# A change to a kernel

A Trainium2 kernel in Tile for eight cores. Each change is traced through the code before it is run; then its result is given, and at the end why.

## The inputs

From the reference program:

~~~python
D_MODEL = 1024
BATCH = 1
SEQ = 256
DEPTH = 2
HEAD_DIM = 64
N_HEADS = D_MODEL // HEAD_DIM
H_DSA = N_HEADS // 2
H_FOX = N_HEADS - H_DSA
D_LATENT = D_MODEL // 8
H_IDX = 8
D_IDX = 64
TOPK_MAX = 256
Q_BLOCK = 128
D_FF = ((8 * D_MODEL // 3 + 127) // 128) * 128
N_BUCKETS = 32
MAX_DISTANCE = 128
EPS = 1e-6
NEG = -1e30
kernel_name = 'hybrid_dsa_fox_macaron'
_drawn_inputs = setup_float32
def setup_float32(seed: int = 0) -> dict:
    key = jax.random.key(0)
    ks = jax.random.split(key, 20)
    in_width = H_DSA * HEAD_DIM + D_LATENT + H_IDX * D_IDX + D_IDX + H_IDX + 3 * H_FOX * HEAD_DIM + H_FOX
    f32 = jnp.float32
    def nrm(k, shape, fan_in):
        return jax.random.normal(k, shape, f32) * (fan_in ** -0.5)
    def gain(k, shape):
        return 1.0 + 0.05 * jax.random.normal(k, shape, f32)
    return {
        'x': jax.random.normal(ks[0], (BATCH, SEQ, D_MODEL), f32),
        'ffn1_norm': gain(ks[1], (DEPTH, D_MODEL)),
        'ffn1_gate': nrm(ks[2], (DEPTH, D_MODEL, D_FF), D_MODEL),
        'ffn1_up': nrm(ks[3], (DEPTH, D_MODEL, D_FF), D_MODEL),
        'ffn1_down': nrm(ks[4], (DEPTH, D_FF, D_MODEL), D_FF),
        'mix_norm': gain(ks[5], (DEPTH, D_MODEL)),
        'w_in': nrm(ks[6], (DEPTH, D_MODEL, in_width), D_MODEL),
        'b_forget': 2.0 + 3.0 * jax.random.uniform(ks[7], (DEPTH, H_FOX), f32),
        'ckv_norm': gain(ks[8], (DEPTH, D_LATENT)),
        'w_uk': nrm(ks[9], (DEPTH, D_LATENT, H_DSA, HEAD_DIM), D_LATENT),
        'w_uv': nrm(ks[10], (DEPTH, D_LATENT, H_DSA, HEAD_DIM), D_LATENT),
        'w_out': nrm(ks[11], (DEPTH, D_MODEL, D_MODEL), D_MODEL),
        'ffn2_norm': gain(ks[12], (DEPTH, D_MODEL)),
        'ffn2_gate': nrm(ks[13], (DEPTH, D_MODEL, D_FF), D_MODEL),
        'ffn2_up': nrm(ks[14], (DEPTH, D_MODEL, D_FF), D_MODEL),
        'ffn2_down': nrm(ks[15], (DEPTH, D_FF, D_MODEL), D_FF),
        'rel_bias': 0.5 * jax.random.normal(ks[16], (N_BUCKETS, H_DSA), f32),
        'final_norm': gain(ks[17], (D_MODEL,)),
    }
def setup_float32(seed=0):
    import zlib
    import numpy as np
    out = dict(_drawn_inputs(seed))
    spreads = {}
    factors = {}
    for name, (base, spread) in spreads.items():
        noise = np.random.default_rng([zlib.crc32(name.encode()), seed]).standard_normal(out[name].shape)
        drawn = base * np.exp(spread * noise) if base else spread * noise
        out[name] = __import__('jax').numpy.asarray(drawn.astype(out[name].dtype))
    for name, factor in factors.items():
        out[name] = (out[name] * factor).astype(out[name].dtype)
    return out
def setup_inputs():
    return {k: jnp.asarray(v).astype(jnp.bfloat16) for k, v in setup_float32(0).items()}
~~~

## The kernel

This version passes the check below. Lines that stand in the diff are not repeated here, as marked.

~~~python
# ... lines 1 to 3 stand in the diff
import concourse.bass as bass
from concourse import mybir
dt = mybir.dt
ALU = mybir.AluOpType
ACT = mybir.ActivationFunctionType
AX = mybir.AxisListType
BF, F32 = dt.bfloat16, dt.float32
NCORE = 8
D = 1024
S = 256
L = 2
FF = 2816
FC = FF // NCORE
KC = D // 128
EPS = 1e-6
NEG = -1e30
TAKEN = -3e38
TOPK = 64
GROUPS = [list(range(NCORE))]
def input_shard_spec():
    ax = ("core_a", "core_b", "hbm")
    return {
        "ffn1_gate": (None, None, ax),
        "ffn1_up": (None, None, ax),
        "ffn1_down": (None, ax, None),
        "ffn2_gate": (None, None, ax),
        "ffn2_up": (None, None, ax),
        "ffn2_down": (None, ax, None),
    }
def _bucket(dist):
    n = np.maximum(dist, 0)
    nf = np.maximum(n, 1).astype(np.float32)
    large = 16 + (np.log(nf / np.float32(16)) / np.float32(math.log(128 / 16)) * np.float32(16)).astype(np.int32)
    return np.where(n < 16, n, np.minimum(large, 31))
def _tables():
    bf = ml_dtypes.bfloat16
    c128 = np.zeros((128, 512), np.float32)
    c128[:, 0:128] = np.eye(128)
    c128[:, 128:256] = 1.0
    q, s = np.arange(128)[:, None], np.arange(128)[None, :]
    c128[:, 256:384] = np.where(s <= q, 0.0, NEG)
    c128[0:16, 384:512] = np.repeat(np.eye(16), 8, axis=1)
    row = np.arange(128)
    par, qr, pair = row // 64, row % 64 // 4, row % 4
    f32 = np.zeros((128, 144), np.float32)
    f32[row, qr] = 1.0
    f32[2 * pair + par, 16 + row] = 1.0
    j = np.arange(384)
    onehot = np.zeros((33, 384), np.float32)
    past = j <= 255
    onehot[_bucket(255 - j)[past], j[past]] = 1.0
    onehot[32, ~past] = NEG
    t = 128 + 16 * np.arange(8)[:, None, None] + np.arange(16)[None, :, None]
    masks = np.where(np.arange(256)[None, None, :] <= t, 0.0, NEG).astype(np.float32)
    return c128.astype(bf), f32, onehot.astype(bf), masks
def kernel(tc, ins, outs):
    nc = tc.nc
    x, out = ins["x"], outs[0]
    pe, ve, ac, po, sy = nc.tensor, nc.vector, nc.scalar, nc.gpsimd, nc.sync
    t128, tf32, tone, tmask = _tables()
    c128_d = nc.inline_tensor(t128, name="c128")
    f32_d = nc.inline_tensor(tf32, name="cf32")
    one_d = nc.inline_tensor(tone, name="conehot")
    mask_d = nc.inline_tensor(tmask, name="cmask")
    pid = sy.partition_id()
    with (
        tc.sbuf_pool(name="const", bufs=1) as cp,
        tc.sbuf_pool(name="weights", bufs=1) as wp,
        tc.sbuf_pool(name="recv", bufs=1) as rp,
        tc.sbuf_pool(name="work", bufs=2) as kp,
        tc.psum_pool(name="psum", bufs=1) as pp,
    ):
        def ctile(shape, dtype, name, pool=cp):
# ... lines 77 to 89 stand in the diff
            ac.dma_start(out=graw[i * 16 : i * 16 + 16, :], in_=ins[n].rearrange("l (c p) -> (l c) p", p=128))
        ac.dma_start(out=graw[48:56, :], in_=ins["final_norm"].rearrange("(c p) -> c p", p=128))
        gains = ctile([128, 7, KC], F32, "gains")
        f32c = ctile([128, 144], F32, "f32c")
        ac.dma_start(out=f32c[:], in_=f32_d[:, :])
        sel, headsel = f32c[:, 0:16], f32c[0:8, 16:144]
        relw = ctile([33, 31 * 8], BF, "relw")
        po.memset(relw[:], 0.0)
        po.memset(relw[32:33, 120:128], 1.0)
        ac.dma_start(out=relw[0:32, 120:128], in_=ins["rel_bias"][:, :])
        negone, posone = ctile([1, 128], F32, "negone"), ctile([1, 128], F32, "posone")
        po.memset(negone[:], -1.0)
        po.memset(posone[:], 1.0)
        epsd, epsc = ctile([128, 1], F32, "epsd"), ctile([128, 1], F32, "epsc")
        po.memset(epsd[:], D * EPS)
        po.memset(epsc[:], 128 * EPS)
        ac.preload_act_table_set("natural_log_exp_and_others")
# ... lines 107 to 116 stand in the diff
            po.memset(G[:, KC * FC:], 0.0)
            po.memset(U[:, KC * FC:], 0.0)
            for k in range(0, KC, 4):
                for t, n in ((G, "gate"), (U, "up")):
                    load(
                        1077,
                        t[:, k * FC : (k + 4) * FC].rearrange("p (c f) -> p c f", c=4),
                        ins[f"ffn{which}_{n}"][l].rearrange("(c p) f -> p c f", p=128)[:, k : k + 4, :],
                    )
            dsrc = ins[f"ffn{which}_down"][l]
            load(795, Dn[:, 0, :], dsrc[0:128])
            load(795, Dn[:, 1, :], dsrc[128:256])
# ... lines 129 to 134 stand in the diff
                W[n] = ctile([128, KC, width], BF, f"W{n}{l}", wp)
            po.memset(W["c"][:, :, 0:64], 0.0)
            for k in range(0, KC, 4):
                load(1589, W["qi"][:, k : k + 4, :], w[:, k : k + 4, 640:1152])
            load(820, W["kw"][:], w[:, :, 1152:1224])
            load(728, W["a"][:, :, 0:64], w[:, :, bass.ds(pid * 64, 64)])
            load(728, W["a"][:, :, 64:128], w[:, :, bass.ds(1224 + pid * 64, 64)])
            load(448, W["c"][:, :, 0:1], w[:, :, bass.ds(2760 + pid, 1)])
            load(728, W["c"][:, :, 64:128], w[:, :, bass.ds(1736 + pid * 64, 64)])
            load(1456, W["g"][:, :, 0:128], w[:, :, 512:640])
            load(728, W["g"][:, :, 128:192], w[:, :, bass.ds(2248 + pid * 64, 64)])
            ukr = ctile([128, 128], BF, f"ukr{l}", wp)
            po.memset(ukr[:, 64:128], 0.0)
            load(91, ukr[:, 0:64], ins["w_uk"][l].rearrange("c h d -> c (h d)")[:, bass.ds(pid * 64, 64)])
            bfg = ctile([1, 1], BF, f"bf{l}", wp)
# ... lines 150 to 155 stand in the diff
            for i in range(2):
                for k in range(0, 8, 4):
                    load(
                        1589,
                        wo[64 * i : 64 * i + 64, k : k + 4],
# ... lines 161 to 170 stand in the diff
                ve.tensor_scalar(W["gc"][:], gc[:], math.sqrt(128.0), None, ALU.mult)
# ... lines 172 to 199 stand in the diff
            shared.append(t[:])
            return t
        AG = [rbuf([128, 8, 128], f"ag{X}") for X in range(2)]
        RS = [[rbuf([128, 8, 64], f"rs{X}{b}") for b in range(2)] for X in range(2)]
        QL = [[rbuf([128, 8, 16], f"ql{l}{X}") for X in range(2)] for l in range(L)]
        OB = [[rbuf([128, 8, 16], f"or{l}{X}") for X in range(2)] for l in range(L)]
        with tc.collective(replica_groups=GROUPS, shared_outs=shared, sems=2 * (1 + 9 * L)) as cc:
            free = list(cc.sems)
            def gather(dst, src):
                sem = free.pop()
                inc = cc.remote_dma_broadcast_einops(dst, src, remote_sem=sem, repeat="R p f -> S p R f")
                cc.wait_inc(sem, inc, acquire=[dst])
            def scatter(dst, src):
# ... lines 213 to 242 stand in the diff
                    return pe.matmul(
# ... lines 244 to 407 stand in the diff
                rc, lc = wk([128, 1], F32, "rc"), wk([128, 1], F32, "lc")
# ... lines 409 to 495 stand in the diff
                        kvs[l] = {
# ... lines 497 to 541 stand in the diff
~~~

## The check

Each version is built for the chip and then run in the instruction-level simulator with its race detector on. The run must end, and the outputs must be finite and agree with the reference within bounds. A version can fail by a data race, a semaphore race, a deadlock, NaN or inf, wrong values, a read of memory that it has not written, or a refusal by the build. The simulator fills memory that was never written with NaN and refuses most reads of bytes that still belong to an earlier tile. Tile gives a tile its slot at its first write; tiles of one tag take their slots in the order in which the code first writes them, while other ready work may be reordered; a deadlock over slots is found when the kernel is built.

## Change 1, to the kernel above

~~~diff
--- before.py
+++ after.py
@@ -1,3 +1,5 @@
+import heapq
+import itertools
 import math
 import ml_dtypes
 import numpy as np
@@ -77,13 +79,22 @@
             return pool.tile(shape, dtype, name=name, tag=name)
         def wk(shape, dtype, name, bufs=2):
             return kp.tile(shape, dtype, name=name, tag=name, bufs=bufs)
-        BUFS = {"gu": 3, "dn": 2, "m": 3}
-        def bank(tag, shape, dtype=F32):
-            return pp.tile(shape, dtype, name=tag, tag=tag, bufs=BUFS[tag])
+        free_banks = list(range(8))
+        in_use = {}
+        def bank(shape, dtype=F32):
+            i = free_banks.pop(0)
+            t = pp.tile(shape, dtype, name=f"bank{i}", tag=f"bank{i}", bufs=1)
+            in_use[id(t)] = (i, t)
+            return t
+        def release(*tiles):
+            for t in tiles:
+                free_banks.append(in_use.pop(id(t))[0])
         xo = ctile([16, 2, D], BF, "xo")
         sy.dma_start(out=xo[:], in_=x[0].rearrange("(two p) d -> p two d", two=2)[bass.ds(pid * 16, 16)])
         c128 = ctile([128, 512], BF, "c128")
         sy.dma_start(out=c128[:], in_=c128_d[:, :])
+        win = ctile([33, 272], BF, "win")
+        sy.dma_start(out=win[:], in_=one_d[:, bass.ds(112 - pid * 16, 272)])
         ident, ones, maskf, selT = c128[:, 0:128], c128[:, 128:256], c128[:, 256:384], c128[0:16, 384:512]
         graw = ctile([56, 128], BF, "graw")
         for i, n in enumerate(("ffn1_norm", "mix_norm", "ffn2_norm")):
@@ -107,10 +118,12 @@
         one8 = ctile([8, 1], F32, "one8")
         po.memset(one8[:], 1.0)
         chunks = []
+        part = [None]
         def load(ns, out_, in_):
             with nc.allow_non_contiguous_dma(reason="columns of a weight"):
-                chunks.append((ns, sy.dma_start(out=out_, in_=in_)))
+                chunks.append((ns, sy.dma_start(out=out_, in_=in_), part[0]))
         def load_ffn(l, which):
+            part[0] = (l, which)
             G = ctile([128, KC * FC + 32], BF, f"G{l}{which}", wp)
             U = ctile([128, KC * FC + 32], BF, f"U{l}{which}", wp)
             Dn = ctile([128, 3, D], BF, f"D{l}{which}", wp)
@@ -129,6 +142,7 @@
             load(596, Dn[0:96, 2, :], dsrc[256:352])
             return G, U, Dn
         def load_mix(l):
+            part[0] = (l, "proj")
             W = {}
             w = ins["w_in"][l].rearrange("(c p) f -> p c f", p=128)
             for n, width in (("qi", 512), ("kw", 72), ("a", 128), ("c", 128), ("g", 192)):
@@ -150,6 +164,7 @@
             load(10, bfg[:], ins["b_forget"][l : l + 1, bass.ds(pid, 1)])
             gc = ctile([128, 128], BF, f"gc{l}", wp)
             load(182, gc[:], ins["ckv_norm"][l : l + 1, :].to_broadcast([128, 128]))
+            part[0] = (l, "out")
             W["uv"] = ctile([128, 512], BF, f"uv{l}", wp)
             load(364, W["uv"][:], ins["w_uv"][l].rearrange("c h d -> c (h d)"))
             W["wo"] = wo = ctile([128, 8, D], BF, f"wo{l}", wp)
@@ -161,10 +176,11 @@
                         ins["w_out"][l][512 * i + 64 * k : 512 * i + 64 * k + 256].rearrange("(h d) f -> d h f", h=4),
                     )
             def finish():
-                pt = bank("m", [128, 128], BF)
+                pt = bank([128, 128], BF)
                 pe.transpose(pt[:], ukr[:], ident)
                 W["uk"] = ctile([128, 128], BF, f"uk{l}", wp)
                 ve.tensor_copy(W["uk"][0:64, :], pt[0:64, :])
+                release(pt)
                 W["bf"] = ctile([1, 1], F32, f"bff{l}", wp)
                 ve.tensor_copy(W["bf"][:], bfg[:])
                 W["gc"] = ctile([128, 128], F32, f"gcf{l}", wp)
@@ -172,28 +188,33 @@
             W["finish"] = finish
             return W
         weights = {(0, 1): load_ffn(0, 1)}
-        win = ctile([33, 272], BF, "win")
-        sy.dma_start(out=win[:], in_=one_d[:, bass.ds(112 - pid * 16, 272)])
+        upfront = len(chunks)
         masks = ctile([16, 256], F32, "masks")
         sy.dma_start(out=masks[:], in_=mask_d[bass.ds(pid, 1), :, :].squeeze(0))
         weights[0, "mix"] = load_mix(0)
-        upfront = len(chunks)
         weights[0, 2] = load_ffn(0, 2)
         weights[1, 1] = load_ffn(1, 1)
         weights[1, "mix"] = load_mix(1)
         weights[1, 2] = load_ffn(1, 2)
         queue = chunks[upfront:]
         def feed(inst, ns):
+            last_event[0] = inst
             while queue and ns > 0:
-                t, d = queue.pop(0)
-                ns -= t
-                tc.add_manual_dep(
-                    d.ins, inst.ins.name, mybir.DependencyInfo(mybir.DependencyClass.Sync, mybir.DependencyReason.DATA),
-                    reason="paced load",
-                )
-        pg_ = bank("m", [128, 56], BF)
+                ns -= queue[0][0]
+                after(inst)
+        def after(inst):
+            tc.add_manual_dep(
+                queue.pop(0)[1].ins, inst.ins.name,
+                mybir.DependencyInfo(mybir.DependencyClass.Sync, mybir.DependencyReason.DATA), reason="paced load",
+            )
+        last_event = [None]
+        def require(p):
+            while any(c[2] == p for c in queue):
+                after(last_event[0])
+        pg_ = bank([128, 56], BF)
         pe.transpose(pg_[:], graw[:], ident[0:56, 0:56])
         ve.tensor_scalar(gains[:].rearrange("p n c -> p (n c)"), pg_[:], 32.0, None, ALU.mult)
+        release(pg_)
         shared = []
         def rbuf(shape, name):
             t = ctile(shape, BF, name, rp)
@@ -213,30 +234,71 @@
                 sem = free.pop()
                 inc = cc.remote_dma_broadcast_einops(dst, src, remote_sem=sem, rearrange="R p S f -> S p R f")
                 cc.wait_inc(sem, inc, acquire=[dst])
-            def norm_gather(h, gain, X, squares=None):
-                sq = squares or wk([128, KC, 16], BF, "sq")
-                done = 4 if squares else 0
+            events, count, pe_free = [], itertools.count(), [0.0]
+            def spawn(thread, t):
+                heapq.heappush(events, (t, next(count), thread))
+            def run():
+                while events:
+                    t, _, thread = heapq.heappop(events)
+                    if t - pe_free[0] > 0.45 and free_banks:
+                        keep_warm(1)
+                        pe_free[0] = max(pe_free[0], t - 0.6) + 0.26
+                    nxt = next(thread, None)
+                    if nxt is not None:
+                        spawn(thread, nxt)
+            def busy(t, d):
+                pe_free[0] = max(pe_free[0], t) + d
+            def keep_warm(n):
+                w = bank([128, 512])
+                for _ in range(n):
+                    pe.matmul(w[:], ident, c128[:], start=True, stop=True)
+                release(w)
+            def norm_gather(h, gain, X, t, then, sq=None):
+                if sq is None:
+                    sq = wk([128, KC, 16], BF, "sq")
+                    done = 0
+                else:
+                    done = 4
+                yield t + 0.1
                 ac.activation(sq[:, done:], h[:, done:], ACT.Square)
                 hg = wk([128, KC, 16], F32, "hg")
                 ve.tensor_tensor(hg[:], h[:], gains[:, gain].unsqueeze(2).to_broadcast([128, KC, 16]), ALU.mult)
-                st = bank("m", [128, 16])
+                yield t + 0.4
+                st = bank([128, 16])
+                busy(t + 0.4, 0.2)
                 for c in range(KC):
                     pe.matmul(st[:], ones, sq[:, c, :], start=(c == 0), stop=(c == KC - 1))
+                yield t + 0.8
                 lg = wk([128, 16], F32, "lg")
                 ac.activation(lg[:], st[:], ACT.Ln, bias=epsd[:])
+                release(st)
                 rstd = wk([128, 16], F32, "rstd")
                 ac.activation(rstd[:], lg[:], ACT.Exp, scale=-0.5)
+                yield t + 1.3
                 hn = wk([128, KC, 16], BF, "hn", 4)
                 ve.tensor_tensor(hn[:], hg[:], rstd[:].unsqueeze(1).to_broadcast([128, KC, 16]), ALU.mult)
                 gather(AG[X][:], hn[:].rearrange("p c t -> p (c t)"))
-                return hn
+                then(hn, t + 3.0)
             def view(X):
                 return AG[X][:].rearrange("p r (c t) -> p r c t", c=KC)
-            def ffn(h, X, W, budget, gain, by_row=False):
+            def silu(gu, act, j, t):
+                yield t
+                n = 128 if j < 2 else 96
+                e = wk([128, 128], F32, "e", 4)
+                ac.activation(e[0:n], gu[0:n, 0, :], ACT.Exp, scale=-1.0)
+                ac.activation(e[0:n], e[0:n], ACT.Ln, bias=1.0)
+                ac.activation(e[0:n], e[0:n], ACT.Exp, scale=-1.0)
+                yield t + 0.95
+                ve.tensor_tensor(e[0:n], e[0:n], gu[0:n, 0, :], ALU.mult)
+                ve.tensor_tensor(act[0:n, j, :], e[0:n], gu[0:n, 1, :], ALU.mult)
+                release(gu)
+            def ffn(h, X, W, part_, budgets, gain, t, then, by_row=False):
                 G, U, Dn = W
+                if part_ in [c[2] for c in queue]:
+                    require(part_)
                 hv = view(X)
                 act = wk([128, 3, 128], BF, "act")
-                gu = [bank("gu", [128, 2, 128]) for _ in range(3)]
+                gu = [None] * 3
                 def project(j, i, c):
                     w = (G, U)[i]
                     o = c * FC + j * 128
@@ -244,164 +306,259 @@
                         gu[j][:, i, :], w[:, o : o + 128], hv[:, :, c, :],
                         start=(i == 0 and c == 0), stop=(c == KC - 1), skip_group_check=True,
                     )
-                def sigmoid(j):
-                    n = 128 if j < 2 else 96
-                    e = wk([128, 128], F32, "e", 6)
-                    ac.activation(e[0:n], gu[j][0:n, 0, :], ACT.Exp, scale=-1.0)
-                    ac.activation(e[0:n], e[0:n], ACT.Ln, bias=1.0)
-                    ac.activation(e[0:n], e[0:n], ACT.Exp, scale=-1.0)
-                    return e
-                def times(j, e, i, out_):
-                    n = 128 if j < 2 else 96
-                    ve.tensor_tensor(out_, e[0:n], gu[j][0:n, i, :], ALU.mult)
-                e = {}
-                steps = [(0, 0), (0, 1), (1, 0), (2, 0), (1, 1), (2, 1)]
                 if by_row:
+                    yield t
+                    gu = [bank([128, 2, 128]) for _ in range(3)]
                     for c in range(KC):
-                        for j, i in steps:
-                            project(j, i, c)
-                for k, (j, i) in enumerate(steps):
-                    if k in (2, 4):
-                        yield
-                    if not by_row:
-                        for c in range(KC):
-                            m = project(j, i, c)
+                        for j in range(3):
+                            m = project(j, 0, c)
+                            project(j, 1, c)
+                            if c == 0 and j == 0:
+                                feed(m, budgets[0])
+                    busy(t, 3.2)
+                    for j in range(3):
+                        spawn(silu(gu[j], act, j, t + 3.4 + 0.8 * j), t + 3.4 + 0.8 * j)
+                    d = t + 3.2
+                else:
+                    for j in range(3):
+                        yield t + 1.05 * j
+                        gu[j] = bank([128, 2, 128])
+                        for i in range(2):
+                            for c in range(KC):
+                                m = project(j, i, c)
+                            if j == 0 and i == 0:
+                                feed(m, budgets[0])
+                        busy(t + 1.05 * j, 1.05)
+                        spawn(silu(gu[j], act, j, t + 1.05 * j + 1.3), t + 1.05 * j + 1.25)
+                    d = t + 3.15
+                pd = [None] * 2
+                for k, at in enumerate((d, d + 0.6, d + 1.5)):
+                    yield at
+                    busy(at, 0.53)
+                    n = 128 if k < 2 else 96
+                    for b in range(2):
                         if k == 0:
-                            feed(m, budget)
-                    n = 128 if j < 2 else 96
-                    if i == 0:
-                        e[j] = sigmoid(j)
-                        times(j, e[j], 0, e[j][0:n])
-                    else:
-                        times(j, e[j], 1, act[0:n, j, :])
-                yield
-                for b in range(2):
-                    pd = bank("dn", [128, 4, 128])
-                    for k in range(3):
-                        n = 128 if k < 2 else 96
+                            pd[b] = bank([128, 4, 128])
                         for i in range(4):
                             c = b * 4 + i
-                            pe.matmul(
-                                pd[:, i, :], Dn[0:n, k, c * 128 : c * 128 + 128], act[0:n, k, :],
+                            m = pe.matmul(
+                                pd[b][:, i, :], Dn[0:n, k, c * 128 : c * 128 + 128], act[0:n, k, :],
                                 start=(k == 0 and i == 0), stop=(k == 2), skip_group_check=True,
                             )
+                feed(m, budgets[1])
+                for b in range(2):
+                    yield d + 2.0 + 0.3 * b
                     dn = wk([128, 8, 4, 16], BF, "dn", 3)
                     for i, eng in ((0, ac.copy), (2, ve.tensor_copy)):
-                        eng(dn[:].rearrange("p s c t -> p c s t")[:, i : i + 2], pd[:, i : i + 2, :].rearrange("p c (s t) -> p c s t", s=8))
+                        eng(dn[:].rearrange("p s c t -> p c s t")[:, i : i + 2], pd[b][:, i : i + 2, :].rearrange("p c (s t) -> p c s t", s=8))
+                    release(pd[b])
                     scatter(RS[X][b][:], dn[:].rearrange("p s c t -> p s (c t)"))
-                yield
                 hn = wk([128, KC, 16], F32, "h", 4)
                 sq = wk([128, KC, 16], BF, "sq")
+                at = d + 3.4
                 for b in range(2):
-                    ps = bank("m", [128, 64])
+                    yield at
+                    busy(at, 0.22)
+                    ps = bank([128, 64])
                     for r in range(8):
                         m = pe.matmul(ps[:], ident, RS[X][b][:, r, :], start=(r == 0), stop=(r == 7))
                         if r == 0 and b == 1:
-                            feed(m, budget)
+                            feed(m, budgets[2])
+                    at += 0.4
+                    yield at
                     part = slice(4 * b, 4 * b + 4)
                     ve.scalar_tensor_tensor(
                         hn[:, part].rearrange("p c t -> p (c t)"), ps[:], 0.5, h[:, part].rearrange("p c t -> p (c t)"), ALU.mult, ALU.add
                     )
+                    release(ps)
                     if b == 0:
                         ac.activation(sq[:, 0:4], hn[:, 0:4], ACT.Square)
-                        yield
-                hb = norm_gather(hn, gain, X, sq)
-                yield
-                return hn, hb
-            def softmax_t(pl, n, name, copy, pauses):
+                yield from norm_gather(hn, gain, X, at + 0.2, lambda hb, t: then(hn, hb, t), sq)
+            def softmax_t(pl, n, name, copy, t, out_):
+                s = n / 256
+                yield t
                 nm = wk([128, 1], F32, name + "nm")
                 ve.tensor_reduce(nm[:], pl[:, 0:n], AX.X, ALU.max, negate=True)
+                yield t + 0.2 + 0.27 * s
                 p = wk([128, 256], BF, name + "p")
                 sm = wk([128, 1], F32, name + "sm")
                 ac.activation(p[:, 0:n], pl[:, 0:n], ACT.Exp, bias=nm[:], accum_out=sm[:])
-                if pauses:
-                    yield
+                release(pl)
+                t += 0.65 + 0.48 * s
+                yield t
                 rs = wk([128, 1], F32, name + "rs")
                 ve.reciprocal(rs[:], sm[:])
                 pn = wk([128, 256], BF, name + "pn")
                 ve.tensor_scalar(pn[:, 0:n], p[:, 0:n], rs[:], None, ALU.mult)
-                pt = bank("m", [128, 256], BF)
+                yield t + 0.5
+                busy(t + 0.5, 0.13)
+                pt = bank([128, 256], BF)
                 for k in range(n // 128):
                     pe.transpose(pt[:, k * 128 : k * 128 + 128], pn[:, k * 128 : k * 128 + 128], ident)
-                ps = wk([128, 256], BF, name + "pt")
-                copy(ps[:, 0:n], pt[:, 0:n])
-                return ps
-            def mix(h, hn, W, kv, X, l, gain):
+                yield t + 0.85
+                copy(out_[:, 0:n], pt[:, 0:n])
+                release(pt)
+            def mix(h, hn, W, kv, X, l, gain, t, then):
                 n = 128 * (X + 1)
                 cols = slice(X * 128, X * 128 + 128)
                 hv = view(X)
                 tv = lambda a: a.rearrange("p (s t) -> p s t", s=8)
-                pq4 = bank("m", [128, 16, 4])
+                O = OB[l][X]
+                top, step, end = ((t + 2.95, 0.66, t + 8.9), (t + 3.3, 0.92, t + 11.4))[X]
+                yield t - 1.35
+                require((l, "proj"))
+                busy(t - 1.35, 1.2)
+                pq4 = bank([128, 16, 4])
                 for j in range(4):
                     for c in range(KC):
                         pe.matmul(pq4[:, :, j], W["qi"][:, c, 128 * j : 128 * j + 128], hn[:, c, :], start=(j == 0 and c == 0), stop=(c == KC - 1), skip_group_check=True)
-                pw8 = bank("m", [8, 16])
+                pw8 = bank([8, 16])
                 for c in range(KC):
                     pe.matmul(pw8[:], W["kw"][:, c, 64:72], hn[:, c, :], start=(c == 0), stop=(c == KC - 1))
+                yield t - 0.2
                 qi = wk([128, 64], BF, "qi")
                 ac.copy(qi[:], pq4[:].rearrange("p t j -> p (t j)"))
+                release(pq4)
+                yield t
                 z = wk([8, 128], F32, "z")
                 ve.tensor_tensor(
                     z[:].rearrange("p (a t j) -> p a t j", a=2, t=16), headsel.rearrange("p (a t j) -> p a t j", a=2, t=16),
                     pw8[:].unsqueeze(1).unsqueeze(3).to_broadcast([8, 2, 16, 4]), ALU.mult,
                 )
-                pw = bank("m", [128, 1])
-                pe.matmul(pw[:], z[:], one8[:], start=True, stop=True)
-                wcol = wk([128, 1], F32, "wcol")
-                ac.copy(wcol[:], pw[:])
-                yield
-                pk = bank("m", [72, 128])
+                release(pw8)
+                pk = bank([72, 128])
+                busy(t, 1.06)
                 for c in range(KC):
                     m = pe.matmul(pk[:], W["kw"][:, c, :], hv[:, :, c, :], start=(c == 0), stop=(c == KC - 1))
                     if c == 0:
                         feed(m, 2200)
+                pw = bank([128, 1])
+                pe.matmul(pw[:], z[:], one8[:], start=True, stop=True)
+                pa = bank([128, 128])
+                for c in range(KC):
+                    pe.matmul(pa[:], W["a"][:, c, :], hv[:, :, c, :], start=(c == 0), stop=(c == KC - 1))
+                yield t + 0.75
+                ac.copy(kv["ki"][64:128, cols], pk[0:64, :])
                 ve.tensor_copy(kv["ki"][0:64, cols], pk[0:64, :])
-                ac.copy(kv["ki"][64:128, cols], pk[0:64, :])
-                pa = bank("gu", [128, 128])
-                for c in range(KC):
-                    pe.matmul(pa[:], W["a"][:, c, :], hv[:, :, c, :], start=(c == 0), stop=(c == KC - 1))
-                prel = bank("m", [128, 256])
+                release(pk)
+                hc = wk([128, KC, 128], BF, "hc")
+                ve.tensor_copy(hc[:].rearrange("p c (r t) -> p c r t", r=8), hv.rearrange("p r c t -> p c r t"))
+                wcol = wk([128, 1], F32, "wcol")
+                ac.copy(wcol[:], pw[:])
+                release(pw)
+                yield t + 1.1
+                busy(t + 1.1, 0.26)
+                prel = bank([128, 256])
                 for a in range(2):
                     hp = slice(64 * a, 64 * a + 64)
                     pe.matmul(prel[hp, 0:n], qi[hp, :], kv["ki"][hp, 0:n], start=True, stop=True)
+                qa = wk([128, 128], BF, "qa")
+                ac.mul(qa[:], pa[:], 0.125)
+                release(pa)
+                yield t + 1.36
+                busy(t + 1.36, 0.53)
+                pc = bank([128, 128])
+                for c in range(KC):
+                    pe.matmul(pc[:], W["c"][:, c, :], hv[:, :, c, :], start=(c == 0), stop=(c == KC - 1))
+                yield t + 1.6
                 rw = wk([128, 256], F32, "rw")
                 ve.tensor_scalar(rw[:, 0:n], prel[:, 0:n], 0.0, wcol[:], ALU.max, ALU.mult)
-                hc = wk([128, KC, 128], BF, "hc")
-                ve.tensor_copy(hc[:].rearrange("p c (r t) -> p c r t", r=8), hv.rearrange("p r c t -> p c r t"))
-                qa = wk([128, 128], BF, "qa")
-                ac.mul(qa[:], pa[:], 0.125)
-                pc = bank("gu", [128, 128])
-                for c in range(KC):
-                    pe.matmul(pc[:], W["c"][:, c, :], hv[:, :, c, :], start=(c == 0), stop=(c == KC - 1))
-                psc = bank("m", [16, 256])
+                release(prel)
+                yield t + 1.9
+                busy(t + 1.9, 0.07)
+                pl = bank([128, 128])
+                pe.matmul(pl[:], W["uk"][0:64, :], qa[0:64, :], start=True, stop=True)
+                yield t + 2.0
+                busy(t + 2.0, 0.53)
+                psc = bank([16, 256])
                 pe.matmul(psc[:, 0:n], sel, rw[:, 0:n], start=True, stop=True)
+                spawn(own_head(pc, pl, qa, hc, hv, W, kv, X, l, t), t + 2.15)
+                yield top - 0.3
                 work = wk([16, 256], F32, "work")
                 ve.tensor_tensor(work[:, 0:n], psc[:, 0:n], masks[:, 256 - n : 256], ALU.add)
-                pl = bank("gu", [128, 128])
-                pe.matmul(pl[:], W["uk"][0:64, :], qa[0:64, :], start=True, stop=True)
+                release(psc)
+                m8 = wk([16, 8], F32, "m8")
+                for r in range(TOPK // 8):
+                    yield top + step * r
+                    ve.max(m8[:], work[:, 0:n])
+                    yield top + step * (r + 0.5)
+                    m = ve.match_replace(work[:, 0:n], m8[:], work[:, 0:n], TAKEN)
+                    if r % 2:
+                        feed(m, 1000)
+                yield end
+                mb = wk([16, 256], BF, "mb")
+                ve.tensor_scalar(mb[:, 0:n], work[:, 0:n], -2e38, NEG, ALU.is_gt, ALU.mult)
+                yield end + 0.02
+                busy(end, 0.4)
+                pq = bank([128, 256])
+                pe.matmul(pq[:, 0:n], qvs[l, X][:], kv["ct"][:, 0:n], start=True, stop=False)
+                pe.matmul(pq[:, 0:n], ident, bias[:, 256 - n : 256], start=False, stop=False)
+                pe.matmul(pq[:, 0:n], selT, mb[:, 0:n], start=False, stop=True)
+                pt = wk([128, 256], BF, "dpt")
+                yield from softmax_t(pq, n, "d", ve.tensor_copy, end + 0.6, pt)
+                t = end + (2.5 if X == 0 else 2.9)
+                yield t
+                busy(t, 0.13)
+                pol = bank([128, 128])
+                for k in range(X + 1):
+                    pe.matmul(pol[:], kv["c"][:, k, :], pt[:, k * 128 : k * 128 + 128], start=(k == 0), stop=(k == X))
+                yield t + 0.3
+                ol = wk([128, 128], BF, "ol")
+                ve.tensor_copy(ol[:], pol[:])
+                release(pol)
+                yield t + 0.6
+                require((l, "out"))
+                busy(t + 0.6, 0.25)
+                po_ = bank([64, 8, 16])
+                olv = ol[:].rearrange("c (t h) -> c h t", h=8)
+                for hh in range(8):
+                    pe.matmul(po_[:, hh, :], W["uv"][:, hh * 64 : hh * 64 + 64], olv[:, hh, :], start=True, stop=True)
+                yield t + 1.0
+                ve.tensor_copy(O[0:64], po_[:])
+                release(po_)
+                yield t + 1.35
+                busy(t + 1.35, 1.75)
+                pw_ = bank([128, KC, 16])
+                for hh in range(8):
+                    for c in range(KC):
+                        pe.matmul(
+                            pw_[:, c, :], W["wo"][:, hh, c * 128 : c * 128 + 128], O[:, hh, :],
+                            start=(hh == 0 and c == 0), stop=(hh == 7), skip_group_check=True,
+                        )
+                yield t + 3.25
+                out_ = wk([128, KC, 16], F32, "h", 4)
+                ve.tensor_tensor(out_[:], pw_[:], h[:], ALU.add)
+                release(pw_)
+                yield from norm_gather(out_, gain, X, t + 3.45, lambda hb, t: then(out_, hb, t))
+            def own_head(pc, pl, qa, hc, hv, W, kv, X, l, t):
+                n = 128 * (X + 1)
+                cols = slice(X * 128, X * 128 + 128)
+                tv = lambda a: a.rearrange("p (s t) -> p s t", s=8)
+                O = OB[l][X]
+                yield t + 2.15
                 QS = wk([128, 8, 16], BF, "QS")
                 ac.copy(QS[:], tv(pl[:]))
+                release(pl)
                 scatter(QL[l][X][:], QS[:])
-                m8 = wk([16, 8], F32, "m8")
-                def top8(rounds):
-                    for r in range(rounds):
-                        ve.max(m8[:], work[:, 0:n])
-                        m = ve.match_replace(work[:, 0:n], m8[:], work[:, 0:n], TAKEN)
-                    feed(m, 1000)
-                yield
-                ac.copy(kv["fk"][64:128, cols], pc[64:128, :])
+                fm = wk([1, 128], F32, "fm")
+                ve.tensor_scalar(fm[:], pc[0:1, :], W["bf"][:], 0.0, ALU.add, ALU.min)
                 fa = wk([1, 128], F32, "fa")
                 ac.activation(fa[:], pc[0:1, :], ACT.Abs, bias=W["bf"][:])
+                ac.copy(kv["fk"][64:128, cols], pc[64:128, :])
+                release(pc)
                 fe = wk([1, 128], F32, "fe")
                 ac.activation(fe[:], fa[:], ACT.Exp, scale=-1.0)
                 fl = wk([1, 128], F32, "fl")
                 ac.activation(fl[:], fe[:], ACT.Ln, bias=1.0)
-                fm = wk([1, 128], F32, "fm")
-                ve.tensor_scalar(fm[:], pc[0:1, :], W["bf"][:], 0.0, ALU.add, ALU.min)
-                top8(1)
-                pgc = bank("dn", [128, 192])
+                yield t + 2.6
+                busy(t + 2.6, 0.8)
+                pgc = bank([128, 192])
                 for c in range(KC):
                     pe.matmul(pgc[:], hc[:, c, :], W["g"][:, c, :], start=(c == 0), stop=(c == KC - 1))
+                yield t + 3.5
+                lf = wk([1, 128], F32, "lf")
+                po.tensor_tensor(lf[:], fm[:], fl[:], ALU.subtract)
+                yield t + 3.65
                 junk = wk([128, 128], BF, "junk")
                 ss = wk([128, 1], F32, "ss")
                 ac.activation(junk[:], pgc[:, 0:128], ACT.Square, accum_out=ss[:])
@@ -409,87 +566,67 @@
                 ac.activation(lc[:], ss[:], ACT.Ln, bias=epsc[:])
                 ac.activation(rc[:], lc[:], ACT.Exp, scale=-0.5)
                 ac.copy(kv["v"][:, X, :], pgc[:, 128:192])
-                lf = wk([1, 128], F32, "lf")
-                ve.tensor_tensor(lf[:], fm[:], fl[:], ALU.subtract)
+                yield t + 4.0
                 init = 0.0 if X == 0 else kv["cum"][0:1, 127:128]
                 ve.tensor_tensor_scan(kv["cum"][0:1, cols], posone[:], lf[:], init, ALU.mult, ALU.add)
-                top8(1)
+                qv = qvs[l, X] = wk([128, 128], BF, "qv")
+                ac.copy(qv[:].rearrange("p (t r) -> p r t", r=8), QL[l][X][:])
+                yield t + 4.6
                 ve.scalar_tensor_tensor(kv["c"][:, X, :], pgc[:, 0:128], rc[:], W["gc"][:], ALU.mult, ALU.mult)
-                pct = bank("m", [128, 128], BF)
-                pe.transpose(pct[:], kv["c"][:, X, :], ident)
-                ac.copy(kv["ct"][:, cols], pct[:])
-                yield
-                pf = bank("gu", [128, 256])
+                release(pgc)
+                busy(t + 4.6, 0.75)
+                pf = bank([128, 256])
                 pe.matmul(pf[:, 0:n], qa[64:128, :], kv["fk"][64:128, 0:n], start=True, stop=False)
                 pe.matmul(pf[:, 0:n], negone[:], kv["cum"][0:1, 0:n], start=False, stop=False)
                 pe.matmul(pf[:, n - 128 : n], ident, maskf, start=False, stop=True)
-                top8(1)
-                g = softmax_t(pf, n, "f", ac.copy, True)
-                next(g)
-                top8(1)
-                yield
-                try:
-                    next(g)
-                except StopIteration as e:
-                    pt = e.value
-                top8(1)
-                pvf = bank("m", [128, 128])
+                yield t + 5.3
+                busy(t + 5.3, 0.07)
+                pct = bank([128, 128], BF)
+                pe.transpose(pct[:], kv["c"][:, X, :], ident)
+                yield t + 5.6
+                ac.copy(kv["ct"][:, cols], pct[:])
+                release(pct)
+                pt = wk([128, 256], BF, "fpt")
+                yield from softmax_t(pf, n, "f", ac.copy, t + 5.65, pt)
+                yield t + 8.0
+                busy(t + 8.0, 0.13)
+                pvf = bank([128, 128])
                 for k in range(X + 1):
                     pe.matmul(pvf[64:128, :], kv["v"][:, k, :], pt[:, k * 128 : k * 128 + 128], start=(k == 0), stop=(k == X))
+                yield t + 8.3
                 FS = wk([128, 8, 16], BF, "FS")
                 ac.copy(FS[64:128], tv(pvf[64:128, :]))
-                O = OB[l][X]
+                release(pvf)
                 scatter(O[64:128], FS[64:128])
-                top8(1)
-                yield
-                top8(1)
-                yield
-                top8(1)
-                mb = wk([16, 256], BF, "mb")
-                ve.tensor_scalar(mb[:, 0:n], work[:, 0:n], -2e38, NEG, ALU.is_gt, ALU.mult)
-                yield
-                qv = wk([128, 128], BF, "qv")
-                ac.copy(qv[:].rearrange("p (t r) -> p r t", r=8), QL[l][X][:])
-                pq = bank("m", [128, 256])
-                pe.matmul(pq[:, 0:n], qv[:], kv["ct"][:, 0:n], start=True, stop=False)
-                pe.matmul(pq[:, 0:n], ident, bias[:, 256 - n : 256], start=False, stop=False)
-                pe.matmul(pq[:, 0:n], selT, mb[:, 0:n], start=False, stop=True)
-                pt = yield from softmax_t(pq, n, "d", ve.tensor_copy, True)
-                yield
-                pol = bank("m", [128, 128])
-                for k in range(X + 1):
-                    pe.matmul(pol[:], kv["c"][:, k, :], pt[:, k * 128 : k * 128 + 128], start=(k == 0), stop=(k == X))
-                ol = wk([128, 128], BF, "ol")
-                ve.tensor_copy(ol[:], pol[:])
-                po_ = bank("m", [64, 8, 16])
-                olv = ol[:].rearrange("c (t h) -> c h t", h=8)
-                for hh in range(8):
-                    pe.matmul(po_[:, hh, :], W["uv"][:, hh * 64 : hh * 64 + 64], olv[:, hh, :], start=True, stop=True)
-                ve.tensor_copy(O[0:64], po_[:])
-                yield
-                pw_ = bank("m", [128, KC, 16])
-                for hh in range(8):
-                    for c in range(KC):
-                        pe.matmul(
-                            pw_[:, c, :], W["wo"][:, hh, c * 128 : c * 128 + 128], O[:, hh, :],
-                            start=(hh == 0 and c == 0), stop=(hh == 7), skip_group_check=True,
-                        )
-                out_ = wk([128, KC, 16], F32, "h", 4)
-                ve.tensor_tensor(out_[:], pw_[:], h[:], ALU.add)
-                yield
-                hb = norm_gather(out_, gain, X)
-                yield
-                return out_, hb
-            def chain(X):
-                pt = bank("m", [128, KC, 16], BF)
+            def finish(X, t):
+                yield t
+                fc = wk([128, KC, 128], BF, "hc")
+                ve.tensor_copy(fc[:].rearrange("p c (r t) -> p c r t", r=8), view(X).rearrange("p r c t -> p c r t"))
+                yield t + 0.45
+                busy(t + 0.45, 0.6)
+                py = bank([128, D], BF)
+                for c in range(KC):
+                    pe.transpose(py[:, c * 128 : c * 128 + 128], fc[:, c, :], ident)
+                yield t + 1.2
+                yt = wk([128, D], BF, "yt", 1)
+                ve.tensor_copy(yt[:], py[:])
+                release(py)
+                sy.dma_start(out=out[0, X * 128 : X * 128 + 128, :], in_=yt[:])
+            def start(X, t):
+                yield t
+                pt = bank([128, KC, 16], BF)
                 for c in range(KC):
                     pe.transpose(pt[:, c, :], xo[:, X, c * 128 : c * 128 + 128], ident[0:16, 0:16])
                 h = wk([128, KC, 16], F32, "h", 4)
                 ve.tensor_copy(h[:], pt[:])
-                norm_gather(h, 0, X)
-                yield
-                for l in range(L):
-                    h, hb = yield from ffn(h, X, weights[l, 1], 1500 if l else 0, 2 + l, by_row=(l == 0 and X == 0))
+                release(pt)
+                yield from norm_gather(h, 0, X, t + 0.9, lambda hb, t: stage(0, 0, X, h, hb, START + SKEW * X))
+            def stage(l, k, X, h, hb, t):
+                if l == L:
+                    spawn(finish(X, t), t)
+                    return
+                then = lambda h, hb, t: stage(l + (k == 2), (k + 1) % 3, X, h, hb, t)
+                if k == 1:
                     W = weights[l, "mix"]
                     if X == 0:
                         W["finish"]()
@@ -497,45 +634,27 @@
                             "ki": wk([128, 256], BF, "ki", 1), "fk": wk([128, 256], BF, "fk", 1), "ct": wk([128, 256], BF, "ct", 1),
                             "c": wk([128, 2, 128], BF, "ckv", 1), "v": wk([128, 2, 64], BF, "v", 1), "cum": wk([1, 256], F32, "cum", 1),
                         }
-                    h, hb = yield from mix(h, hb, W, kvs[l], X, l, 4 + l)
-                    h, hb = yield from ffn(h, X, weights[l, 2], 1500, 1 if l < L - 1 else 6)
-                fc = wk([128, KC, 128], BF, "hc")
-                ve.tensor_copy(fc[:].rearrange("p c (r t) -> p c r t", r=8), view(X).rearrange("p r c t -> p c r t"))
-                py = bank("dn", [128, D], BF)
-                for c in range(KC):
-                    pe.transpose(py[:, c * 128 : c * 128 + 128], fc[:, c, :], ident)
-                yt = wk([128, D], BF, "yt", 1)
-                ve.tensor_copy(yt[:], py[:])
-                sy.dma_start(out=out[0, X * 128 : X * 128 + 128, :], in_=yt[:])
-            def position_bias():
-                pb = bank("m", [128, 256])
+                    spawn(mix(h, hb, W, kvs[l], X, l, 4 + l, t, then), t - 1.35)
+                    return
+                budgets = (1100, 0, 1100)
+                if l == 0 and k == 0:
+                    budgets = ((3200, 800, 1500), (0, 1500, 1500))[X]
+                gain = 2 + l if k == 0 else 1 if l < L - 1 else 6
+                spawn(ffn(h, X, weights[l, 1 if k == 0 else 2], (l, 1 if k == 0 else 2), budgets, gain, t, then, by_row=(l == 0 and k == 0 and X == 0)), t)
+            def position_bias(t):
+                yield t
+                busy(t, 2.0)
+                pb = bank([128, 256])
                 for q in range(16):
                     pe.matmul(pb[:], relw[:, (15 - q) * 8 : (15 - q) * 8 + 128], win[:, 15 - q : 271 - q], start=(q == 0), stop=(q == 15))
+                yield t + 3.6
                 ve.tensor_copy(bias[:], pb[:])
+                release(pb)
             bias = ctile([128, 256], BF, "bias")
-            kvs = {}
-            f_at = (0, 1.0, 1.9, 3.2, 6.0, 6.6)
-            m_at = (
-                (-1.4, 0, 2.3, 4.2, 5.0, 6.2, 6.9, 7.6, 8.6, 9.5, 10.9, 13.0),
-                (-1.4, 0, 2.3, 4.6, 5.6, 7.3, 8.4, 9.5, 10.6, 11.5, 13.0, 15.1),
-            )
-            stage = ((9.3, 16.0), (9.3, 18.5))
-            plan = []
-            for X in range(2):
-                t = 5.0 + 4.4 * X
-                plan.append((0.1 * X, X))
-                for l in range(L):
-                    plan += [(t + a, X) for a in f_at]
-                    t += stage[X][0]
-                    plan += [(t + a, X) for a in m_at[X]]
-                    t += stage[X][1]
-                    plan += [(t + a, X) for a in f_at]
-                    t += stage[X][0]
-                plan.append((t, X))
-            plan.sort()
-            halves = [chain(0), chain(1)]
+            kvs, qvs = {}, {}
+            START, SKEW = 11.0, 5.2
             with tc.manual_schedule():
-                for i, (_, X) in enumerate(plan):
-                    next(halves[X], None)
-                    if i == 1:
-                        position_bias()
+                spawn(start(0, 4.5), 4.5)
+                spawn(start(1, 5.0), 5.0)
+                spawn(position_bias(7.0), 7.0)
+                run()
~~~

### Trace

1. The diff in order.
   - Imports: `heapq`, `itertools`.
   - `bank`: tags gu/dn/m give way to eight tags `bank0`..`bank7` of one buffer, a list `free_banks`, and `release`.
   - `win` DMA moves up.
   - `chunks` entries get a third field, `part`; `upfront` now counts only `load_ffn(0, 1)`.
   - `feed`, `after`, `require` pace the weight loads.
   - `spawn`/`run`: a heap of generators by time; `keep_warm` adds matmuls that nobody reads.
   - `norm_gather`, `silu`, `ffn`, `softmax_t`, `mix`, `own_head`, `finish`, `start`, `position_bias` become timed threads. Tag `e` goes from 6 to 4 buffers, and `lf` moves to GpSimd.
   - The plan table is replaced by three `spawn` calls and `run()`.

2. Banks. Does a reused bank lose data? `release(gu)` follows both `ve.tensor_tensor` reads, `release(pl)` in `softmax_t` follows the `Exp`, and `release(pgc)` follows `scalar_tensor_tensor`. Each next tile of that tag is traced after the old tile's last reader, so Tile orders its first write behind that reader. The widest tiles, `[128, 512]` F32 and `[128, 1024]` BF, are 2048 bytes, one bank each. No reuse hazard appears in these lines.

3. Accumulation flags. In `pd`, `start=(k == 0 and i == 0)` is the first matmul in each `pd[b]`. The Trainium skill's PSUM page says that such a matmul clears the bits of the bank, and that later ones overwrite where the bit is clear. Columns i=1..3 at k=0 therefore overwrite, and k=1, 2 add. In `gu[j]`, (i=0, c=0) comes first in both orders. Sound.

4. Loads and `finish()`. Can a load wait on an instruction that follows its own reader? The l=0 queue begins qi, qi, kw, a, a, c, c, g, g, ukr, bfg, gc.
   - Half 0 runs its first FFN at t=11. `feed` 3200 pops qi, qi, kw; 800 pops a, a; 1500 pops c, c, g(1456). Left: g(728), ukr, bfg, gc.
   - `W["finish"]()` is traced at d+5.7 = 19.9 and reads `ukr`. `require((0, "proj"))` runs at 20.25 with `last_event` from 18.0.
   - Half 1's feeds fall at 16.2 and 20.85, so none lies between 19.9 and 20.25. The load waits on a PE matmul ahead of the transpose.
   - For l=1, `finish` is at 58.85 and `require` at 59.2; half 1's nearest feed is at 58.05. Same result. No cycle.

5. Semaphores. The collective takes `2 * (1 + 9 * L)` = 38. Per half there is 1 in `start`, and per layer two FFNs of 3 plus a mix of 3, so 19 per half and 38 in all. The count matches.

6. `lf` on GpSimd: `fm` and `fl` are SBUF F32 tiles `[1, 128]` written at t+2.15, and `lf` is traced at t+3.5. No PSUM operand is involved. Legal and ordered.

7. The mix chain. Is each handed-over value produced in trace order? `qvs[l, X]` is set at t+4.0, and `ct` is written at t+5.6; both are read at `end + 0.02`, t+8.92 at the earliest. `kv["cum"]` of half 0 is traced at 25.6, and half 1 reads column 127 at 30.75. In order.

8. The ordinary FFN branch. Is `act[:, k]` written before the down projection reads it?
   - `silu` gets t + 1.05j + 1.3, and its multiply that writes `act` comes after `yield t + 0.95`: t+2.25, t+3.30, t+4.35.
   - d = t+3.15, and the down steps are at d, d+0.6, d+1.5: t+3.15, t+3.75, t+4.65.
   - Each write precedes its read, by 0.90, 0.45 and 0.30. This branch is ordered.

9. The `by_row` branch, used for l=0, k=0, X=0, the first FFN of the run, t=11. The lines are `spawn(silu(gu[j], act, j, t + 3.4 + 0.8 * j), t + 3.4 + 0.8 * j)` and `d = t + 3.2`.
   - `silu(0)` wakes at 14.4, issues its three activations, and yields 15.35; there `ve.tensor_tensor(act[0:n, j, :], ...)` writes chunk 0. Chunks 1 and 2 are written at 16.15 and 16.95.
   - The down loop runs `for k, at in enumerate((d, d + 0.6, d + 1.5))` with d=14.2: 14.2, 14.8, 15.7.
   - `run()` pops the lowest time. The ffn thread is popped at 14.2 and traces eight matmuls reading `act[0:128, 0, :]`, before `silu(0)` has even begun at 14.4.
   - At 14.8 it traces reads of chunk 1, written at 16.15. At 15.7 it reads chunk 2, written at 16.95.

10. Does anything else write this `act`, or hold the reads back? `act = wk([128, 3, 128], BF, "act")` is a fresh tile per `ffn` call; its only writer is the last multiply in `silu`. The times are constants, `busy` only adjusts `pe_free` for `keep_warm`, and `yield` hands back absolute times. Tile takes dependencies from the order in which instructions are traced, and a read traced before any write gets no edge from the later write. The later write at best becomes a write after read. Chunk 0 is thus read on every core, on every schedule, with nothing written to that tile at all. It is also the first use of tag `act`, so not even an earlier tile's bytes stand there.

11. Remaining places. `h` has four buffers; with two halves each holding an old and a new `h`, four are alive at most. The third FFN write of `h` (36.25) takes the slot of half 0's first, last read at 18.4. Bank occupancy at the busiest overlap is not summed over every moment; an empty `free_banks` would raise in `pop(0)`, but nothing traced shows that before t=14.2, where position bias, released at 10.6, is gone and three `gu` banks plus two `pd` banks make five.

12. Weighing. The placement of `d` in the `by_row` branch is certain and met early: the down projection is issued ahead of the gating that produces its moving operand. Here a read of a tile that no instruction has yet written is to be refused when the simulator meets unwritten bytes. NaN downstream is the same fault seen later. The forecast is a read of never-written memory.

Verdict before the run: it reads memory that it has not written, or goes out of bounds (chance of passing: 4 in 100).

### Result

The version read memory that it had not written, or went out of bounds.

~~~text
concourse.bass_interp.WorkerFailure: Worker process crashed during simulation: 1 (exit code 1), 2 (exit code 1), 3 (exit code 1), 4 (exit code 1), 5 (exit code 1), 6 (exit code 1), 7 (exit code 1), 8 (exit code 1)
Worker 1 raised RuntimeError: Attempt to read data for sbuf tensor act_367 (id: 78) accessed memory that's uninitialized
(The other workers' errors are in this exception's `raised`, and on stderr.)
~~~

## Trying a fix

Step 9 found it, with step 10: `act_367` is the `act` tile of the `by_row` call, whose down projection is traced at 14.2, 14.8 and 15.7 while `silu` writes its chunks at 15.35, 16.15 and 16.95. All eight workers stop there. The gating threads have to wake earlier.

~~~diff
--- before.py
+++ after.py
@@ -318,5 +318,5 @@
                     busy(t, 3.2)
                     for j in range(3):
-                        spawn(silu(gu[j], act, j, t + 3.4 + 0.8 * j), t + 3.4 + 0.8 * j)
+                        spawn(silu(gu[j], act, j, t + 2.0 + 0.6 * j), t + 2.0 + 0.6 * j)
                     d = t + 3.2
                 else:
~~~

The chunks are now written at 13.95, 14.55 and 15.15, ahead of reads at 14.2, 14.8 and 15.7. All projections are traced at 11, so `silu` still follows its PSUM writers. No other thread is due between 12 and 16.2, and `d` is unchanged, so the order of loads and halves stands. Banks peak at four per FFN and four or fewer per mix, within eight. The remaining risk is a second fault after the first FFN. Chance of passing: 80 in 100.

The patched version passed the check.

The pass confirms that waking `silu` earlier puts each write of `act` before its read; the patched version was not run on a chip. It cures the fault, without added order or lost parts of the change. The gating now wakes at 13.0, before the 14.2 that `busy(t, 3.2)` books; moving `d` later would keep that estimate. "All eight workers stop there": all eight crashed, but the printed message gives the tensor for worker 1 alone.

## Why change 1 failed

The dependencies that Tile takes from accesses follow issue order, as step 10 says from the settled behaviour of Tile, so they never make a read issued first wait for a later write. Before the change one generator issued every multiply into `act`, then a bare `yield`, then the down projection. By the code a chip would be harmed too: the matmuls would multiply whatever bytes the slot held. Not run on a chip.

The trace in hindsight. The forecast was right, and for the real cause; steps 9 and 10 decided it. Step 8's times for the other branch hold as well.

Step 11 is wrong where it calls the write of `h` at 36.25 "The third FFN write": that write is the addition after the output projection in half 0's first `mix`. Its slot and times are right. It is the fifth `h` tile, after one from each `start` and one from each half's first FFN (first written at 18.0 and 23.15), and half 0's first `h` is read until the additions at 18.0 and 18.4. The doubt about bank counts is settled for the patched version, whose build would have raised on an empty `free_banks`; its times are those of the change except for the first FFN's gating, which now gives back its three `gu` banks earlier.

To carry over. When a fixed program order is replaced by threads sorted on hand-written times, list for every tile the issue time of each write and each read in every branch, counting the yields inside the writer. Check that each read is issued after the write whose value it needs, and before any write that replaces that value.
